# A change to a kernel

A Trainium2 kernel in raw Bass. Each change is traced through the code before it is run; then its result is given, and at the end why.

## The inputs

From the reference program:

~~~python
D_MODEL = 1024
BATCH = 1
SEQ = 512
DEPTH = 1
HEAD_DIM = 64
RET_HEADS = 8
DSA_HEADS = 8
RET_WIDTH = RET_HEADS * HEAD_DIM
DSA_WIDTH = DSA_HEADS * HEAD_DIM
MIX_WIDTH = RET_WIDTH + DSA_WIDTH
IDX_HEADS = 8
IDX_DIM = 64
TOPK_MAX = 256
RET_CHUNK = 128
Q_BLOCK = 128
D_FF = 2816
CONV_WIDTH = 3
ROPE_THETA = 10000.0
EPS = 1e-6
IN_SIZES = (RET_WIDTH, RET_WIDTH, RET_WIDTH, RET_WIDTH,
            DSA_WIDTH, HEAD_DIM, HEAD_DIM,
            IDX_HEADS * IDX_DIM, IDX_DIM, IDX_HEADS)
IN_WIDTH = 4 * RET_WIDTH + DSA_WIDTH + 2 * HEAD_DIM + IDX_HEADS * IDX_DIM + IDX_DIM + IDX_HEADS
DEPTH_2 = 2
N_A_LAYERS = DEPTH_2 // 2
N_B_LAYERS = DEPTH_2 - N_A_LAYERS
HGRN_EXPAND = 128
HGRN_HEADS = D_MODEL // HGRN_EXPAND
HGRN_DK = HGRN_EXPAND
HGRN_DV = D_MODEL // HGRN_HEADS
HGRN_D_KEY = HGRN_HEADS * HGRN_DK
HGRN_D_VAL = HGRN_HEADS * HGRN_DV
HGRN_CHUNK = 64
NSA_HEADS = 16
NSA_KV_HEADS = 4
NSA_GROUP = NSA_HEADS // NSA_KV_HEADS
N_BRANCH = 3
CMP_BLOCK = 32
def setup_inputs(seed=0):
    out = dict(first_inputs(seed))
    for name, value in second_inputs(seed + 1).items():
        if name != "x":
            out[name + "_2"] = value
    return out
def setup_inputs(seed=0):
    import zlib
    import numpy as np
    out = dict(_drawn_inputs(seed))
    spreads = {}
    factors = {'mix_norm_post': 3.308,
     'ffn_norm_pre': 3.174,
     'ffn_norm_post': 4.669,
     'conv_b': 6.691,
     'ada_b_2': 3.399,
     'norm_mix_2': 8.0,
     'norm_ffn_2': 8.0,
     'hgrn_out_norm_2': 8.0,
     'kv_ada_b_2': 8.0,
     'kv_norm_2': 27.059,
     'nsa_k_norm_2': 25.988,
     'cmp_pos_2': 30.129,
     'nsa_q_norm_2': 27.963}
    for name, (base, spread) in spreads.items():
        noise = np.random.default_rng([zlib.crc32(name.encode()), seed]).standard_normal(out[name].shape)
        drawn = base * np.exp(spread * noise) if base else spread * noise
        out[name] = __import__('jax').numpy.asarray(drawn.astype(out[name].dtype))
    for name, factor in factors.items():
        out[name] = (out[name] * factor).astype(out[name].dtype)
    return out
~~~

## The kernel

This version passes the check below. Parts that the changes do not touch are left out, as marked.

~~~python
from contextlib import ExitStack
import numpy as np
import concourse.bass as bass
from concourse import mybir
F32 = mybir.dt.float32
F32R = mybir.dt.float32r
I8 = mybir.dt.int8
ALU = mybir.AluOpType
ACT = mybir.ActivationFunctionType
AX = mybir.AxisListType.X
P = 128
S = 512
NT = S // P
D = 1024
KT = D // P
# ... lines 16 to 18 left out
DFF = 2816
FT = DFF // P
# ... lines 21 to 64 left out
def build(nc, io, out):
    ctx = ExitStack()
    with ctx:
# ... lines 68 to 71 left out
        ps = ctx.enter_context(nc.psum_tensor("ps", [P, 8, HALF], F32))
# ... lines 73 to 76 left out
        x_hi = over("x_hi", [P, KT, S], 0)
        x_lo = over("x_lo", [P, KT, S], KT * S + 19456)
# ... lines 79 to 85 left out
        x2_lo = over("x2_lo", [P, KT, S], KT * S + 16384)
        w2_hi = over("w2_hi", [P, 3, HALF], KT * S + 20480)
        w2_lo = over("w2_lo", [P, 3, HALF], KT * S + 20480 + 3 * HALF)
        xkv_hi = over("xkv_hi", [P, KT, S], KT * S + 23552)
# ... lines 90 to 135 left out
        def plan_bank(key, bank=None, counted=True):
# ... lines 137 to 144 left out
        def open_bank(key):
            b, _, free = bank_use[key]
            if free > 0:
                nc.tensor.wait_ge(FREE[b], free)
            return ps[:, b]
# ... lines 150 to 170 left out
        def unit(key, pieces, release, release_first=None):
# ... lines 172 to 176 left out
        def arrived(eng, key, halves=(0, 1)):
# ... lines 178 to 183 left out
        def columns(w, c0, n, at=0, width=None):
# ... lines 185 to 208 left out
        ADA = [(0, j) for j in range(6)] + [(1, j) for j in range(4)] + [(2, j) for j in range(2)] \
            + [(1, 4), (1, 5)] + [(2, j) for j in range(2, 6)] + [(4, j) for j in range(4)] + [(3, j) for j in range(6)]
        ADA_N = {mj: n for n, mj in enumerate(ADA)}
# ... lines 212 to 214 left out
        ada_down = {0: ADA[10:12], 1: ADA[22:26]}
        ADA_ROWS = [mj for mj in ADA if mj not in ada_down[0] + ada_down[1]]
        def ada_unit(m, j):
            unit(("ada", m, j), columns(ADA_W[m], j * HALF, HALF), ("sem", "acc_done", ADA_N[(m, j)] + 1),
                 ("sem", "acc_half", ADA_N[(m, j)] + 1))
# ... lines 220 to 223 left out
        def plan_piece(key, last_bank=None):
# ... lines 225 to 334 left out
        H_UNITS = [("hf", 0), ("hf", 1), ("hq", 0), ("hq", 1), ("hg", 0), ("hg", 1), ("hi", 0), ("hi", 1)]
        H_PIECES = [(key, k) for key in H_UNITS for k in range(KT)]
# ... lines 337 to 340 left out
        for key in H_UNITS:
# ... lines 342 to 364 left out
        N_UNITS = [("kvc", 0), ("kvs", 0), ("kvs", 1), ("nq", 0), ("nq", 1), ("nq", 2)]
        N_WIDTH = {key: 512 if key[0] != "nq" else (384, 384, 304)[key[1]] for key in N_UNITS}
        N_PIECES = [(key, k) for key in N_UNITS for k in range(KT)]
        N_LAG = KT + 2
        for key in N_UNITS:
# ... lines 370 to 496 left out
        vec_at, at = {}, 0
# ... lines 498 to 513 left out
        MOD_READY = {m: i + 1 for i, m in enumerate(MOD_ORDER)}
# ... lines 515 to 549 left out
                evacuated(eng, ("up", i, k // 2, 2 + k % 2))
        def tok_keys(name):
            return [(u, t, (name, u, t)) for u in range(2) for t in range(NT)]
        def down_keys(i):
            return [(u, t, ("down", i, 2 * t + u)) for u in range(2) for t in range(NT)]
# ... lines 555 to 561 stand in the diff
            order = [(half, t) for half in range(2) for t in range(NT)]
            PARTS.append(order if stage in HALF_FIRST else sorted(order, key=lambda part: part[1]))
            done = STAGE_DONE[-1] if STAGE_DONE else 0
            if stage not in FOLDED:
                for n, (half, t) in enumerate(PARTS[-1]):
                    X_DONE[stage, t, half] = done + (n + 1 if stage >= 2 else t + 1)
                done += 2 * NT if stage >= 2 else NT
            STAGE_DONE.append(done)
# ... lines 570 to 573 left out
        EARLY[2] = [((H_UNITS[0], k), H_UNITS[0], k * S, S) for k in range(3)]
        EARLY[4] = [((N_UNITS[0], k), N_UNITS[0], k * S, S) for k in range(3)]
        RET_HALVINGS = HD.bit_length() - 1
        OUT_N = {"mix1": 0, "mix3": 2}
        HELD = 3
        DOWN_ORDER = [(FT - 3, 0), (FT - 3, 1), (FT - 2, 0), (FT - 1, 0), (FT - 2, 1), (FT - 1, 1)]
# ... lines 580 to 585 left out
        def _(sp):
# ... lines 587 to 607 left out
            for n, (pieces, _) in enumerate(units):
# ... lines 609 to 621 left out
        @block.gpsimd
        def _(pool):
            g = nc.gpsimd
            g.memset(ones[:, :], 1.0).then_inc(s["ones_done"], 1)
            g.memset(av_tok[:, NT], 0.0).then_inc(s["zero_done"], 1)
# ... lines 627 to 633 stand in the diff
                if (name, t) == ("rk", 0):
                    for h in range(4, RH):
                        evacuated(pool, ("index", NT - 1, h))
                pool.wait_ge(s["rope_mul"], 2 * (i + 1))
                evacuated(pool, (name, t))
# ... lines 639 to 684 left out
            filled(pool, ("nq", 2, NT - 1))
# ... lines 686 to 702 left out
        def _(act):
# ... lines 704 to 712 left out
            def x_part_ready(stage, t, half):
                if stage in FOLDED:
                    evacuated(act, part_key(stage, half, t))
                else:
                    act.wait_ge(s["x_ready_v"], X_DONE[stage, t, half])
# ... lines 718 to 788 left out
            def norm_out(i):
                if i in MIXER_NORM:
# ... lines 791 to 793 left out
                    for kt in range(KT):
                        if kt >= 2:
                            act.wait_ge(s["x0_split"], KT * MIXER_NORM[i] + kt - 1)
                        p = filled(act, ("xT", i, kt))
                        a.activation(ada_acc[:, kt % 2], p, ACT.Identity, scale=gain[:, kt:kt + 1],
                                     bias=0.0 if shift is None else shift[:, kt:kt + 1]).then_inc(free(("xT", i, kt)), 1)
# ... lines 800 to 802 left out
                if i in FFN_NORM:
# ... lines 804 to 806 left out
                    for kt in range(KT):
                        if kt >= 4:
                            act.wait_ge(s["x_split"], (KT + FT) * FFN_NORM[i] + kt - 3)
                        p = filled(act, ("xT", i, kt))
                        a.activation(ftmp[:, kt % 4], p, ACT.Identity, scale=gain[:, kt:kt + 1],
                                     bias=0.0 if shift is None else shift[:, kt:kt + 1]).then_inc(free(("xT", i, kt)), 1)
# ... lines 813 to 815 left out
                for kt in range(KT):
                    if kt >= 2:
                        act.wait_ge(s["x4_split"], kt - 1)
# ... lines 819 to 823 left out
            def weight_gated(i, k):
                if i in FOLDS:
                    act.wait_ge(s["w_gated"], FT * FOLDS.index(i) + k + 1)
# ... lines 827 to 835 left out
            def out_parts(n, name):
                for kind, i in OUT_STEPS:
                    if kind == "x":
                        p = filled(act, (name, "T", i))
                        a.activation(x_hi[:, i], p, ACT.Copy).then_inc(s["out_hi"], 1)
# ... lines 841 to 853 left out
            def up_first(i, u):
                for q in range(4):
                    buf = ftmp[:, 4 * (u % 2) + q]
                    if i == 0:
# ... lines 858 to 860 left out
                        if u < 2 and q == 0:
                            act.wait_ge(s["x_split"], KT)
# ... lines 863 to 1013 left out
            def h_result(key, k):
                name, u = key
                if name != "hf":
                    if k < 4:
# ... lines 1018 to 1020 left out
                        a.activation(dst, p, ACT.Copy if name == "hi" else ACT.Silu).then_inc(free((name, u, k)), 1)
# ... lines 1022 to 1067 left out
            for i in range(HH + 3):
# ... lines 1069 to 1077 left out
                if i >= 3:
                    p = filled(act, ("mix2", "T", i - 3))
                    a.activation(x_hi[:, i - 3], p, ACT.Copy).then_inc(s["out_hi"], 1)
# ... lines 1081 to 1175 left out
        def _(dve):
# ... lines 1177 to 1185 left out
                v.tensor_scalar(XN[i][:, t], x_tok[:, t], stat[:, 8 + t:9 + t], None, ALU.mult).then_inc(s["xn_ready"], 1)
# ... lines 1187 to 1189 left out
            def norm(i):
# ... lines 1191 to 1196 left out
                if i in MIXER_NORM:
                    for kt in range(KT):
# ... lines 1199 to 1201 left out
                        v.tensor_copy(x_hi[:, kt], ada_acc[:, kt % 2]).then_inc(s["x0_hi"], 1)
                        dve.wait_ge(s["x0_hi"], KT * MIXER_NORM[i] + kt + 1)
                        v.tensor_tensor((x2_lo if i else x0_lo)[:, kt], ada_acc[:, kt % 2], x_hi[:, kt].bitcast(F32), ALU.subtract)\
                            .then_inc(s["x0_split"], 1)
                    return
                if i in FFN_NORM:
                    for kt in range(KT):
                        evacuated(dve, ("xT", i, kt))
                        v.tensor_copy(x_hi[:, kt], ftmp[:, kt % 4]).then_inc(s["whole_done"], 1)
                        dve.wait_ge(s["whole_done"], KT * FFN_NORM[i] + kt + 1)
                        v.tensor_tensor(x_lo[:, kt], ftmp[:, kt % 4], x_hi[:, kt].bitcast(F32), ALU.subtract)\
                            .then_inc(s["x_split"], 1)
# ... lines 1214 to 1216 left out
                for kt in range(KT):
                    dve.wait_ge(s["kv_staged"], kt + 1)
                    v.tensor_copy(xkv_hi[:, kt], ada_acc[:, kt % 2]).then_inc(s["x4_hi"], 1)
                    dve.wait_ge(s["x4_hi"], kt + 1)
                    v.tensor_tensor(xkv_lo[:, kt], ada_acc[:, kt % 2], xkv_hi[:, kt].bitcast(F32), ALU.subtract).then_inc(s["x4_split"], 1)
            def split_q(kt):
                evacuated(dve, ("xT", 4, kt))
                v.tensor_copy(x_hi[:, kt], q_stage[:, kt]).then_inc(s["x4_hi"], 1)
                dve.wait_ge(s["x4_hi"], KT + kt + 1)
                v.tensor_tensor(xq_lo[:, kt], q_stage[:, kt], x_hi[:, kt].bitcast(F32), ALU.subtract).then_inc(s["x4_split"], 1)
# ... lines 1227 to 1233 left out
            def y_added(stage, t):
# ... lines 1235 to 1239 left out
                v.scalar_tensor_tensor(x_tok[:, t], STAGE_Y[stage][:, t], stat[:, 24 + t:25 + t], x_tok[:, t], ALU.mult, ALU.add)\
                    .then_inc(s["x_ready_v"], 1)
# ... lines 1242 to 1257 left out
            def gate_weights(i, k):
                for half in range(2):
                    evacuated(dve, ("ada", 2 * i - 1, 4 + half))
                g0 = next(g for g, (k0, n) in enumerate(down_groups) if k0 <= k < k0 + n)
                k0, n = down_groups[g0]
                h, at = (k - k0) // (n // 2), (k - k0) % (n // 2)
                w = in_halves(arrived(dve, ("down", i, g0), (h,)), n // 2, PIECE)[:, h, at]
                v.tensor_tensor(w, w, row[:, 1, :], ALU.mult).then_inc(s["w_gated"], 1)
# ... lines 1266 to 1276 left out
            def gated_added(stage, half, t):
                evacuated(dve, part_key(stage, half, t))
                f = slice(half * HALF, (half + 1) * HALF)
                v.tensor_tensor(x_tok[:, t, f], x_tok[:, t, f], STAGE_Y[stage][:, t, f], ALU.add).then_inc(s["x_ready_v"], 1)
            def first_half(stage, tiles):
                for n, t in enumerate(tiles):
# ... lines 1283 to 1288 left out
                    if n == len(tiles) - 1:
                        gated_added(stage, 0, t)
            def post_gate(stage, m):
# ... lines 1292 to 1294 left out
                for t in range(NT):
                    if stage in FOLDED:
# ... lines 1297 to 1318 left out
            def out_parts(n, name):
                for kind, i in OUT_STEPS:
# ... lines 1321 to 1323 left out
                    else:
                        out_weight(name, i)
                        first_half(2 * n, FIRST_HALF_AFTER.get(i, ()))
            def out_low(n, name, i):
                dve.wait_ge(s["out_hi"], KT * n + i + 1)
                p = filled(dve, (name, "T", i))
                v.tensor_tensor(x_lo[:, i], p, x_hi[:, i].bitcast(F32), ALU.subtract).then_inc(free((name, "T", i)), 1)
            def out_weight(name, i):
                w = arrived(dve, (name, i // 4), ((i % 4) // 2,))
                low(((name, i // 4), i % 4), w[:, (i % 4) * PIECE:(i % 4 + 1) * PIECE])
# ... lines 1334 to 1339 stand in the diff
                acc = ada_held(m, j)
                if k == 0:
                    if n >= 2 and (m, j) in ADA_ROWS and ADA_ROWS.index((m, j)) >= 2:
                        filled(dve, ("ada",) + ADA_ROWS[ADA_ROWS.index((m, j)) - 2])
                    step(v.tensor_scalar(acc, w[:, 0], c_act[:, 0:1], None, ALU.mult))
                    return
                if k == 4:
                    dve.wait_ge(s["acc_half"], n + 1)
                else:
                    after()
                ins = v.scalar_tensor_tensor(acc, w[:, k], c_act[:, k:k + 1], acc, ALU.mult, ALU.add)
                if k == 3:
                    ins.then_inc(s["acc_half"], 1)
                elif k < KT - 1:
                    step(ins)
                else:
                    ins.then_inc(s["acc_done"], 1)
# ... lines 1357 to 1366 left out
            def ada_columns(i):
                dve.wait_ge(s["columns_in"], i + 1)
                p = ps[:, bank_use["xT", 2 * i + 2, KT - 1][0], (NT - 1) * P:]
                after()
                for n, (m, j) in enumerate(ada_down[i]):
                    ada_column(m, j, p[:, 4 * n:4 * n + 4], s["columns_out"] if n + 1 == len(ada_down[i]) else None)
                dve.wait_ge(s["columns_out"], i + 1)
                after()
                for m, j in ada_down[i]:
                    ada_gain(m, j)
            def ada_column(m, j, p, done):
                dst = mod[:, m, 1, 4 * j:4 * j + 4] if j < 2 else mod[:, m, 0, 4 * (j - 2):4 * (j - 1)]
                ins = v.tensor_tensor(dst, p, vec[:, BIAS + 24 * m + 4 * j:BIAS + 24 * m + 4 * j + 4], ALU.add)
                if done is None:
# ... lines 1381 to 1392 left out
            def low(key, src, to=w_lo, hi=w_hi):
# ... lines 1394 to 1399 left out
                v.tensor_tensor(to[:, n % depth, 0:width], src, hi[:, n % depth, 0:width].bitcast(F32), ALU.subtract).then_inc(s["lo_done"], 1)
# ... lines 1401 to 1403 left out
            def up_taps(i, u, tiles):
                for q in tiles:
# ... lines 1406 to 1427 left out
            def ffn(i):
                for u in range(FFN_UNITS):
# ... lines 1430 to 1438 left out
                    for mj in ada_after.get((i, u - 2), []):
                        ada_out(*mj)
                    for mj in ada_after.get((i, u), []):
                        ada_sum(*mj)
# ... lines 1443 to 1451 left out
                for u in (FFN_UNITS - 2, FFN_UNITS - 1):
                    for mj in ada_after.get((i, u), []):
                        ada_out(*mj)
                up_gated(i, FFN_UNITS - 1)
                for k in (FT - 2, FT - 1):
                    hid_ready(dve, i, k)
                for g, (k0, n) in enumerate(down_groups):
                    w = arrived(dve, ("down", i, g), (0,))
                    for k in range(k0, k0 + n):
                        if k == k0 + n // 2:
                            arrived(dve, ("down", i, g), (1,))
                        low(("down", i, k), in_halves(w, n // 2, PIECE)[:, (k - k0) // (n // 2), (k - k0) % (n // 2)],
                            *((w3_lo, w3_hi) if k == FT - 1 else (w_lo, w_hi)))
                        for kk in range(FT - HELD, FT) if k == FT - HELD else (k,) if 2 <= k < FT - HELD else ():
# ... lines 1466 to 1473 stand in the diff
                v.tensor_tensor(lo, hid[:, k], hi.bitcast(F32), ALU.subtract).then_inc(s["x_split"], 1)
            def rope(src, t, a, b, heads, read=None, elsewhere=False):
                cos, sin, nsin = [rope_t[:, i, t] for i in range(3)]
                sv = src.rearrange("p (h q d) -> p h q d", h=heads, q=2)
                av = a.rearrange("p (h q d) -> p h q d", h=heads, q=2)
# ... lines 1479 to 1487 left out
                if read is None:
# ... lines 1489 to 1545 left out
            def roped(k, t):
# ... lines 1547 to 1552 left out
                if name == "kk":
                    step(v.tensor_copy(av_tok[:, t], p[:, 64:128]))
                    step(v.tensor_scalar(iw[:, t], p[:, 192:200], (RH * HD) ** -0.5, None, ALU.mult))
                    for j, c in enumerate((0, 128)):
# ... lines 1557 to 1944 left out
        def _(pe):
            mm = nc.tensor.matmul
            tr = nc.tensor.transpose
            def keep_busy(b, n, t=0):
                for _ in range(n):
                    tr(b[:, t * P:(t + 1) * P], ident, ident)
            pe.wait_ge(s["ident_in"], 16)
            def vec_turn():
                pe.wait_ge(s["vec_rows_in"], 16 * len(VEC_ROWS))
                b = open_bank("vec")
                tr(b[:, 0:64], vec_rows, ident[0:64, 0:64]).then_inc(full("vec"), 1)
            def other_rows():
                pe.wait_ge(s["rows_in"], ROWS_IN)
                b = open_bank("vec2")
# ... lines 1959 to 1963 left out
            def turn(src, key):
                b = open_bank(key)
# ... lines 1966 to 1968 left out
            BUSY = {0: (15, 0, 0, 0), 1: (0, 26, 0, 0), 2: (0, 12, 4, 0), 3: (0, 0, 0, 0), 4: (0, 0, 0, 0), 5: (0, 0, 0, 0)}
            def norm(i):
                banks = [open_bank(("xT", i, kt)) for kt in range(4)]
                def tiles(t, kts):
                    for kt in kts:
                        ins = tr(banks[kt][:, t * P:(t + 1) * P], XN[i][:, t, kt * P:(kt + 1) * P], ident)
                        if t == NT - 1:
                            ins.then_inc(full(("xT", i, kt)), 1)
                for t in range(2):
                    keep_busy(banks[0], BUSY[i][t], t)
                    pe.wait_ge(s["xn_ready"], NT * i + t + 1)
                    tiles(t, range(4))
                if i == 0:
                    vec_turn()
                banks += [open_bank(("xT", i, kt)) for kt in range(4, KT)]
                for t in range(2):
                    tiles(t, range(4, KT))
                for t in range(2, NT):
                    keep_busy(banks[0], BUSY[i][t], t)
                    pe.wait_ge(s["xn_ready"], NT * i + t + 1)
                    tiles(t, range(KT))
            def norm_of_banks_freed_late(i):
                held, banks, last = i // 2 - 1, {}, NT - 1
                def opened(kts):
                    for kt in kts:
                        banks[kt] = open_bank(("xT", i, kt))
                def tiles(t, kts):
                    for kt in kts:
                        ins = tr(banks[kt][:, t * P:(t + 1) * P], XN[i][:, t, kt * P:(kt + 1) * P], ident)
                        if t == last:
                            ins.then_inc(full(("xT", i, kt)), 1)
# ... lines 2000 to 2022 stand in the diff
                ready(last)
                tiles(last, range(7))
                pe.wait_ge(s["columns_out"], held + 1)
                tiles(last, (7,))
            def split_piece(key, qs, bank_keys, bs, n, xl=x_lo, wh=w_hi, wl=w_lo, order=None, beside=None):
                for q, t in order or [(qs, t) for t in range(NT)]:
                    i = split_at[(key, q)]
                    if t == 0:
                        pe.wait_ge(s["lo_done"], i + 1)
                    hi, lo = [w[:, i % 2, 0:2 * n].rearrange("p (k n) -> p k n", k=2) for w in (wh, wl)]
                    c = slice(t * P, (t + 1) * P)
                    if q == 0:
                        bs[t] = open_bank(bank_keys[t])
                    for k in range(2):
                        b = bs[t][:, 0:n]
                        mm(b, x_hi[:, 2 * q + k, c], hi[:, k], start=((q, k) == (0, 0)), stop=False)
                        mm(b, x_hi[:, 2 * q + k, c], lo[:, k], start=False, stop=False)
                        ins = mm(b, xl[:, 2 * q + k, c], hi[:, k], start=False, stop=((q, k) == (3, 1)))
# ... lines 2041 to 2046 left out
            def ada_row(m, j):
                pe.wait_ge(s["acc_done"], ADA_N[(m, j)] + 1)
                pe.wait_ge(s["ones_done"], 1)
                b = open_bank(("ada", m, j))
                if j < 4:
                    ada_sums(m, j, b).then_inc(full(("ada", m, j)), 1)
                else:
                    mm(b, ones[:, :], ada_held(m, j), start=True, stop=True).then_inc(full(("ada", m, j)), 1)
            def ada_sums(m, j, b, at=0):
                for k in range(4):
                    ins = mm(b[:, at + k:at + k + 1], ada_held(m, j)[:, k * P:(k + 1) * P], ones[:, 0:1], start=True, stop=True)
                return ins
            def ffn(i):
                for u in range(FFN_UNITS):
                    keys = [("up", i, u, j) for j in range(4)]
                    bs = [None] * 4
# ... lines 2063 to 2079 stand in the diff
                            first, last = (q, k) == (0, 0), (q, k) == (3, 1)
                            mm(bs[j], wh[:, k, c], x_hi[:, 2 * q + k], start=first, stop=False)
                            mm(bs[j], wh[:, k, c], x_lo[:, 2 * q + k], start=False, stop=False)
                            ins = mm(bs[j], wl[:, k, c], x_hi[:, 2 * q + k], start=False, stop=last)
                            if last and j < 3:
                                ins.then_inc(full(keys[j]), 1)
                        if q < 3:
                            ins.then_inc(s["piece_done"], 1)
                    ins.then_inc(full(keys[3]), 1)
                    for mj in ada_after.get((i, u - 1), []):
                        ada_row(*mj)
                for mj in ada_after.get((i, FFN_UNITS - 1), []):
                    ada_row(*mj)
                bs = [None] * 8
                steps = [(k, t, half) for k in range(FT - HELD) for t in range(NT) for half in range(2)]
                steps += [(k, t, half) for k, t in DOWN_ORDER for half in range(2)]
                steps += [(k, t, half) for t in (2, 3) for half in range(2) for k in range(FT - HELD, FT)]
                for k, t, half in steps:
                    n = split_at[("down", i, k)]
                    if (t, half) == (0, 0):
                        pe.wait_ge(s["lo_done"], n + 1)
                        pe.wait_ge(s["x_split"], (KT + FT) * i + KT + k + 1)
# ... lines 2102 to 2104 left out
                    if k == 0:
                        bs[2 * t + half] = open_bank(("down", i, 2 * t + half))
                    b = bs[2 * t + half]
                    wh, wl = (w3_hi[:, 0], w3_lo[:, 0]) if k == FT - 1 else (w_hi[:, n % 2], w_lo[:, n % 2])
                    mm(b, hh[:, c], wh[:, f], start=(k == 0), stop=False)
                    mm(b, hh[:, c], wl[:, f], start=False, stop=False)
                    ins = mm(b, hl[:, c], wh[:, f], start=False, stop=(k == FT - 1))
                    if k == FT - 1:
# ... lines 2113 to 2115 left out
            def att_scores(name, j, pairs=(0, 1)):
                unit_of, n_units, _, _ = ATT[name]
                for i in [4 * j + 2 * pair for pair in pairs if 4 * j + 2 * pair < n_units]:
                    pair = [unit_of(i + q) for q in range(2)]
                    banks = [open_bank((name, "S", i + q)) for q in range(2)]
                    for q in range(2):
                        mm(banks[q][:, 0:pair[q]["n"]], pair[q]["q"], pair[q]["k"], start=True, stop=True)\
                            .then_inc(full((name, "S", i + q)), 1)
            def attention(name, turn_half, ahead=0):
                unit_of, n_units, (L, PB, PT, OT), base = ATT[name]
                for j in range(n_units // 4 + 2):
                    if j >= ahead:
                        att_scores(name, j)
                    for i in range(4 * j - 4, 4 * j):
                        if 0 <= i < n_units:
# ... lines 2131 to 2135 left out
                            b = ps[:, bank_use[key][0]] if second else open_bank(key)
# ... lines 2137 to 2141 left out
                    if j >= 3 and j % 2:
                        g = (j - 3) // 2
                        last = g == n_units // 8 - 1
                        if last:
                            turn_half(range(2))
                        b = open_bank((name, "B", g))
# ... lines 2148 to 2151 left out
                        if last:
                            turn_half(range(2, 4))
                    for i in (4 * j - 4, 4 * j - 2):
# ... lines 2155 to 2157 left out
                        b = open_bank((name, "O", i // 8)) if i % 8 == 0 else ps[:, bank_use[name, "O", i // 8][0]]
# ... lines 2159 to 2162 left out
                        for c in range(nb):
                            for q in range(2):
                                ins = mm(b[rows_of(q), slot * P:(slot + 1) * P], pair[q]["v"](c), PT[:, (i + q) % 4, c * P:(c + 1) * P],
# ... lines 2166 to 2168 left out
            def out_gemm(name, src, wait):
                keep_busy(open_bank((name, 0, 0)), 8)
                bs = [None] * NT
                gemm_piece(name, 0, 0, bs)
# ... lines 2173 to 2181 left out
            def piece_gemm(name, done=0, bs=None):
                for u in range(2):
                    if u or not done:
                        bs = [None] * NT
# ... lines 2186 to 2190 left out
            def index_scores(t, i):
# ... lines 2192 to 2197 left out
                banks = [open_bank(("index", t, h)) for h in (i - 1, i)]
                for h, b in zip((i - 1, i), banks):
                    r = rows_of(h % 2)
                    mm(b[:, 0:(t + 1) * P], T1["iq"][r, h // 2, t * P:(t + 1) * P], T1["kk"][r, 1, 0:(t + 1) * P],
                       start=True, stop=True).then_inc(full(("index", t, h)), 1)
            for k, q in P1_PIECES:
                name = P1_ORDER[k]
                if (k, q) == (0, 0):
                    keep_busy(open_bank((name, 0)), 14)
                if k == 0:
                    pe.wait_ge(s["x0_split"], 2 * q + 2)
                if q == 0:
                    bs = [None] * NT
                scores = (lambda i, t=q + 1: index_scores(t, i)) if k == INDEX_UNIT and q < NT - 1 else None
                split_piece(name, q, [(name, t) for t in range(NT)], bs, sum(c for _, c in P1[name]), x0_lo, w0_hi, w0_lo, beside=scores)
                if (k, q) == (0, 2):
                    other_rows()
                if k and P1_ORDER[k - 1] in ROPED:
# ... lines 2216 to 2221 left out
                    b = open_bank((before, "T", q))
# ... lines 2223 to 2229 left out
            for t in range(NT - 1):
                b = open_bank(("ret_kv", t))
                for g in range(4):
                    c = slice(g * P, (g + 1) * P)
                    ins = mm(b[:, c], rk_tok[:, t, c], rv_tok[:, t, c], start=True, stop=True)
# ... lines 2235 to 2238 left out
            for g in range(RH // 2):
                banks = [open_bank(("ret_s", 2 * g + q)) for q in range(2)]
                for m in range(NT):
                    c = slice(m * P, (m + 1) * P)
                    for q in range(2):
                        ins = mm(banks[q][:, c], T1["rk"][rows_of(q), g, c], T1["rq"][rows_of(q), g, c], start=True, stop=True)
# ... lines 2245 to 2248 left out
            obs = [open_bank(("ret_o", t)) for t in range(NT)]
            for h in range(RH):
                f = slice(h * HD, (h + 1) * HD)
                pe.wait_ge(s["decayed"], h + 1)
                for t in range(NT):
                    if t:
                        mm(obs[t][:, f], T1["rq"][:, h // 2, t * P:(t + 1) * P], ret_R[:, t - 1, f], start=True, stop=False)
                    ins = mm(obs[t][:, f], ret_sT[h][:, t * P:(t + 1) * P], rv_tok[:, t, f], start=(t == 0), stop=True)
# ... lines 2257 to 2272 left out
            def lev_products(lv, g):
# ... lines 2274 to 2282 left out
                open_bank(("lev", lv, g))
                if lv >= 5:
                    c = 1 << lv
                    for j in range(2):
                        for at in range(0, S, 2 * c):
                            r = at % P
                            ins = mm(ps[r:r + c, 4 + 2 * (g % 2) + j, at + c:at + 2 * c], HK[:, 2 * g + j, at:at + c],
                                     HQ[:, 2 * g + j, at + c:at + 2 * c], start=True, stop=True)
                    ins.then_inc(full(("lev", lv, g)), 1)
                    return
                for j in range(2):
                    for at in range(0, S, 32):
# ... lines 2295 to 2314 stand in the diff
                        else:
                            ins = mm(bs[j], x[:, k, c], w, start=start, stop=stop)
                    if k == KT - 1:
                        ins.then_inc(full((name, u, j)), 1)
                if k < KT - 1:
                    ins.then_inc(s["piece_done"], 1)
                after_piece = KT * H_UNITS.index(key) + k - LEV_FROM
                if after_piece >= 0:
                    lev_products(*LEV_GROUPS[after_piece])
            for lv, g in LEV_GROUPS[len(H_PIECES) - LEV_FROM:]:
                lev_products(lv, g)
            for u in range(2):
                for t in range(NT):
                    evacuated(pe, ("hi", u, t))
            for i in range(HH + 3):
                if i < HH:
# ... lines 2331 to 2334 left out
                    b = open_bank(("far", h, 0))
                    mm(b[:, 0:P], K[:, 0], Q[:, 1], start=True, stop=True)
                    mm(b[:, P:2 * P], K[:, 2], Q[:, 3], start=True, stop=True).then_inc(full(("far", h, 0)), 1)
                    b = open_bank(("far", h, 1))
                    mm(b[:, 0:P], k8[:, h], Q[:, 2], start=True, stop=True)
                    mm(b[:, P:2 * P], k8[:, h], q8[:, h], start=True, stop=True)
                    mm(b[:, 2 * P:3 * P], K[:, 1], Q[:, 2], start=True, stop=True)
                    mm(b[:, 3 * P:4 * P], K[:, 1], q8[:, h], start=True, stop=True).then_inc(full(("far", h, 1)), 1)
                if 1 <= i <= HH:
# ... lines 2344 to 2349 left out
                    b = open_bank(("ho", h))
                    for t in range(NT):
                        for m in range(t + 1):
                            w = diag[:, h, t * P:(t + 1) * P] if m == t else far[:, h % 4, FAR_AT[m, t]:FAR_AT[m, t] + P]
                            ins = mm(b[:, t * P:(t + 1) * P], w, v_tok[:, m, h * P:(h + 1) * P], start=(m == 0), stop=(m == t))
# ... lines 2355 to 2360 left out
                    if i > HH:
                        gemm_piece("mix2", 0, i - HH - 1, mix2_banks)
                    evacuated(pe, ("ho", i - 3))
                    turn(lambda t: v_tok[:, t, (i - 3) * P:(i - 2) * P], ("mix2", "T", i - 3))
            piece_gemm("mix2", 2, mix2_banks)
# ... lines 2366 to 2387 stand in the diff
                        else:
                            ins = mm(bs[j][:, 0:m], x[:, k, c], w, start=start, stop=stop)
                    if k == KT - 1:
                        ins.then_inc(full((name, u, j)), 1)
                if k < KT - 1:
# ... lines 2393 to 2396 left out
            for t in range(NT):
                pe.wait_ge(s["rope2_done"], t + 1)
                b = open_bank(("kT", t))
# ... lines 2400 to 2402 left out
            def cmp_first(kv, n):
                w = arrived(pe, ("cmp1", kv)).rearrange("p (r n) -> p r n", r=16)
                b = open_bank(("cmp1", kv, n))
                for r in range(16):
                    ins = mm(b[:, 0:4 * NCMP], w[:, r, n * P:(n + 1) * P], win[:, kv, r].rearrange("p h i -> p (h i)"),
                             start=(r == 0), stop=(r == 15))
                ins.then_inc(full(("cmp1", kv, n)), 1)
            def cmp_second():
# ... lines 2411 to 2414 left out
                b = open_bank("cmp2")
                for kv in range(2):
                    for kh in range(NSA_KV):
                        for n in range(2):
                            ins = mm(b[0:NCMP, kv * 256 + kh * HD:kv * 256 + (kh + 1) * HD], h1[:, kv, n, kh], w2_sb[:, kv, n, :],
                                     start=(n == 0), stop=(n == 1))
                ins.then_inc(full("cmp2"), 1)
            def cmp_turn():
                pe.wait_ge(s["cmp_tok"], 1)
                b = open_bank("cmpT")
# ... lines 2425 to 2427 left out
            def q_turn(i, parts=(0, 1), idle=0):
                for n in parts:
                    b = open_bank(("nT", i, n))
                    keep_busy(b, idle)
# ... lines 2432 to 2439 left out
            def cmp_scores(i):
# ... lines 2441 to 2444 left out
                b = open_bank(("cS", i))
                for g in range(4):
                    ins = mm(b[:, g * P:(g + 1) * P], qn_t[:, kp * 4 + g, t * P:(t + 1) * P],
# ... lines 2448 to 2465 left out
            for i in range(len(GROUPS) + 2):
# ... lines 2467 to 2470 left out
                if 1 <= i <= len(GROUPS):
                    pe.wait_ge(s["cmp_p"], i)
                    pe.wait_ge(s["keys_zero"], 1)
                    b = open_bank(("cT", i - 1))
# ... lines 2475 to 2516 left out
~~~

## The check

Each version is built for the chip and then run in the instruction-level simulator with its race detector on. The run must end, and the outputs must be finite and agree with the reference within bounds. A version can fail by a data race, a semaphore race, a deadlock, NaN or inf, wrong values, a read of memory that it has not written, or a refusal by the build. The simulator fills memory that was never written with NaN and refuses most reads of bytes that still belong to an earlier tile.

## Change 1, to the kernel above

~~~diff
--- before.py
+++ after.py
@@ -555,7 +555,7 @@
         STAGE_KEYS = [tok_keys("mix1"), down_keys(0), tok_keys("mix2"), down_keys(1), tok_keys("mix3"), down_keys(2)]
         STAGE_Y = [y1, yf, y2, yf, y3, yf]
         HALF_FIRST = (0, 2, 4)
-        FOLDED = (5,)
+        FOLDED = (3, 5)
         FOLDS = [stage // 2 for stage in FOLDED]
         PARTS, X_DONE, STAGE_DONE = [], {}, []
         for stage in range(6):
@@ -627,7 +627,10 @@
             def load_row(src, i, n):
                 pool.dma_start(row[:, i, :], src.partition_broadcast(P)).then_inc(s["row_in"], 16)
             def load_gate(m):
-                pool.wait_ge(s["x_ready_v"], STAGE_DONE[m])
+                if m in FOLDED:
+                    pool.wait_ge(s["w_gated"], FT)
+                else:
+                    pool.wait_ge(s["x_ready_v"], STAGE_DONE[m])
                 pool.dma_start(row[:, m % 2, :], io["ada_b_2"][m, 2 * D:3 * D].partition_broadcast(P)).then_inc(s[f"gate_row_in{m % 2}"], 16)
             for i, (name, t) in enumerate([(name, t) for name in ROPED if name != "kk" for t in range(NT)]):
                 n = NT * ROPED.index(name) + t
@@ -1334,6 +1337,14 @@
             def ada_sum(m, j):
                 for k in range(KT):
                     ada_term(m, j, k)
+            def ada_share(i, g, at):
+                held = ada_down.get(i, [])
+                if at >= 2 and g < len(held):
+                    for k in (0, 1) if at == 2 else (2, 3, 4):
+                        ada_term(*held[g], k)
+                if at == 0 and 1 <= g <= len(held):
+                    for k in (5, 6, 7):
+                        ada_term(*held[g - 1], k)
             def ada_term(m, j, k):
                 n = ADA_N[(m, j)]
                 w = arrived(dve, ("ada", m, j), (k // 4,)).rearrange("p (k n) -> p k n", k=KT)
@@ -1466,8 +1477,7 @@
                             hid_low(i, kk)
                         if i in FOLDS and k + 2 < FT:
                             gate_weights(i, k + 2)
-                    for mj in ada_down.get(i, [])[g:g + 1]:
-                        ada_sum(*mj)
+                        ada_share(i, g, k - k0)
             def hid_low(i, k):
                 dve.wait_ge(s["hid_hi"], FT * i + k + 1)
                 hi, lo = hid_parts(k)
@@ -2000,23 +2010,30 @@
                 def ready(t):
                     keep_busy(banks[7], BUSY[i][t], t)
                     pe.wait_ge(s["xn_ready"], NT * i + t + 1)
+                def column_sums(n):
+                    if n >= len(ada_down[held]):
+                        return
+                    mj = ada_down[held][n]
+                    pe.wait_ge(s["acc_done"], ADA_N[mj] + 1)
+                    ins = ada_sums(*mj, banks[7], last * P + 4 * n)
+                    if n + 1 == len(ada_down[held]):
+                        ins.then_inc(s["columns_in"], 1)
                 opened((7, 0, 1, 2))
                 ready(0)
                 tiles(0, (7, 0, 1, 2))
+                column_sums(0)
                 opened((3, 4))
                 tiles(0, (3, 4))
+                column_sums(1)
                 ready(1)
                 tiles(1, (7, 0, 1, 2, 3, 4))
+                column_sums(2)
                 opened((5,))
                 tiles(0, (5,))
                 tiles(1, (5,))
+                column_sums(3)
                 ready(2)
                 tiles(2, (7, 0, 1, 2, 3, 4, 5))
-                for n, mj in enumerate(ada_down[held]):
-                    pe.wait_ge(s["acc_done"], ADA_N[mj] + 1)
-                    keep_busy(banks[0], 2, last)
-                    ins = ada_sums(*mj, banks[7], last * P + 4 * n)
-                ins.then_inc(s["columns_in"], 1)
                 opened((6,))
                 for t in range(last):
                     tiles(t, (6,))
@@ -2063,17 +2080,24 @@
                     for q in range(4):
                         n = split_at[("up", i, u, q)]
                         if (u, q) == (0, 0):
-                            keep_busy(open_bank(keys[0]), 12)
+                            keep_busy(open_bank(keys[0]), 6)
                         pe.wait_ge(s["lo_done"], n + 1)
                         if u == 0 and q:
                             pe.wait_ge(s["x_split"], (KT + FT) * i + 2 * q + 2)
                         wh, wl = [w[:, n % 2].rearrange("p (k n) -> p k n", k=2) for w in (w_hi, w_lo)]
                         steps = [(j, k) for j in range(4) for k in range(2)]
                         if (u, q) == (0, 0):
-                            steps = [(j, k) for k in range(2) for j in range(4)]
+                            steps = [(j, 1) for j in range(4)]
+                            pe.wait_ge(s["whole_done"], KT * i + 1)
+                            for j in range(4):
+                                bs[j] = open_bank(keys[j])
+                                mm(bs[j], wh[:, 0, j * P:(j + 1) * P], x_hi[:, 0], start=True, stop=False)
+                                mm(bs[j], wl[:, 0, j * P:(j + 1) * P], x_hi[:, 0], start=False, stop=False)
+                            pe.wait_ge(s["x_split"], (KT + FT) * i + 1)
+                            for j in range(4):
+                                mm(bs[j], wh[:, 0, j * P:(j + 1) * P], x_lo[:, 0], start=False, stop=False)
+                            pe.wait_ge(s["x_split"], (KT + FT) * i + 2)
                         for j, k in steps:
-                            if (u, q) == (0, 0) and j == 0:
-                                pe.wait_ge(s["x_split"], (KT + FT) * i + k + 1)
                             if (q, k) == (0, 0):
                                 bs[j] = open_bank(keys[j])
                             c = slice(j * P, (j + 1) * P)
@@ -2295,20 +2319,28 @@
                         r, c = at % P, slice(at, at + 32)
                         ins = mm(ps[r:r + 32, 4 + 2 * (g % 2) + j, c], HK[:, 2 * g + j, c], HQ[:, 2 * g + j, c], start=True, stop=True)
                 ins.then_inc(full(("lev", lv, g)), 1)
-            keep_busy(open_bank((*H_UNITS[0], 0)), 12)
+            keep_busy(open_bank((*H_UNITS[0], 0)), 6)
             for key, k in H_PIECES:
                 name, u = key
                 n = split_at[(key, k)]
                 pe.wait_ge(s["lo_done"], n + 1)
-                pe.wait_ge(s["x0_split"], KT + k + 1)
                 hi, lo = w2_hi[:, n % 3], w2_lo[:, n % 3]
                 if k == 0:
                     bs = [None] * 4
+                at_once = ((hi, x_hi, True, False), (lo, x_hi, False, False), (hi, x2_lo, False, True))
+                if (key, k) == H_PIECES[0]:
+                    pe.wait_ge(s["x0_hi"], KT + 1)
+                    for j in range(4):
+                        bs[j] = open_bank((name, u, j))
+                        mm(bs[j], hi[:, j * P:(j + 1) * P], x_hi[:, 0], start=True, stop=False)
+                        mm(bs[j], lo[:, j * P:(j + 1) * P], x_hi[:, 0], start=False, stop=False)
+                    at_once = at_once[2:]
+                pe.wait_ge(s["x0_split"], KT + k + 1)
                 for j in range(4):
-                    if k == 0:
+                    if bs[j] is None:
                         bs[j] = open_bank((name, u, j))
                     c = slice(j * P, (j + 1) * P)
-                    for w, x, first, last in ((hi, x_hi, True, False), (lo, x_hi, False, False), (hi, x2_lo, False, True)):
+                    for w, x, first, last in at_once:
                         start, stop = first and k == 0, last and k == KT - 1
                         if name in ("hq", "hf"):
                             ins = mm(bs[j], w[:, c], x[:, k], start=start, stop=stop)
@@ -2366,22 +2398,30 @@
             norm(3)
             ffn(1)
             norm_of_banks_freed_late(4)
-            keep_busy(open_bank((*N_UNITS[0], 0)), 12)
+            keep_busy(open_bank((*N_UNITS[0], 0)), 6)
             for key, k in N_PIECES:
                 name, u = key
                 n = split_at[(key, k)]
                 pe.wait_ge(s["lo_done"], n + 1)
-                pe.wait_ge(s["x4_split"], (KT if name == "nq" else 0) + k + 1)
                 m = N_WIDTH[key]
                 hi, lo = w2_hi[:, n % 3, 0:m], w2_lo[:, n % 3, 0:m]
                 xh, xl = (x_hi, xq_lo) if name == "nq" else (xkv_hi, xkv_lo)
                 if k == 0:
                     bs = [None] * 4
+                at_once = ((hi, xh, True, False), (lo, xh, False, False), (hi, xl, False, True))
+                if (key, k) == N_PIECES[0]:
+                    pe.wait_ge(s["x4_hi"], 1)
+                    for j in range(4):
+                        bs[j] = open_bank((name, u, j))
+                        mm(bs[j], hi[:, j * P:(j + 1) * P], xkv_hi[:, 0], start=True, stop=False)
+                        mm(bs[j], lo[:, j * P:(j + 1) * P], xkv_hi[:, 0], start=False, stop=False)
+                    at_once = at_once[2:]
+                pe.wait_ge(s["x4_split"], (KT if name == "nq" else 0) + k + 1)
                 for j in range(4):
-                    if k == 0:
+                    if bs[j] is None:
                         bs[j] = open_bank((name, u, j))
                     c = slice(j * P, (j + 1) * P)
-                    for w, x, first, last in ((hi, xh, True, False), (lo, xh, False, False), (hi, xl, False, True)):
+                    for w, x, first, last in at_once:
                         start, stop = first and k == 0, last and k == KT - 1
                         if name == "kvc":
                             ins = mm(bs[j], w[:, c], x[:, k], start=start, stop=stop)
~~~

### Trace

1. The hunks, in order.
- H1: `FOLDED` becomes `(3, 5)`, so `FOLDS = [1, 2]`. This touches `X_DONE`, `STAGE_DONE`, `w_gated`, `row[:, 1]` and the weights `("down", 1, g)`.
- H2: `load_gate(m)` waits on `w_gated >= FT` for a folded m, then DMAs into `row[:, m % 2]`.
- H3 and H4: `ada_share` spreads the `ada_term` calls over the down loop. It touches `acc_half`, `acc_done` and `ada_held`.
- H5: `column_sums(n)` moves the `ada_sums` into bank 7 earlier and drops `keep_busy(banks[0], 2, last)`. It touches `columns_in`.
- H6: the first up piece issues its hi products before its lo products, with waits on `whole_done` and `x_split`.
- H7: the same split for the first H piece, with waits on `x0_hi` and `x0_split`.
- H8: the same split for the first N piece, with waits on `x4_hi` and `x4_split`.

2. H1, counts. Stage 3 is at or above 2, so it formerly added `2 * NT = 8` to `done`. The sequence was 4, 8, 16, 24, 32, 32 and is now 4, 8, 16, 16, 24, 24. `X_DONE[3, t, half]` no longer exists. `x_part_ready` branches on `FOLDED` before reading it, and `post_gate` has an `if stage in FOLDED` branch. The body of that branch is left out.

3. H1, `w_gated`. `FT = 2816 / 128 = 22`. `gate_weights(i, k + 2)` runs for k = 0..19, which gives pieces 2..21. The calls for pieces 0 and 1 would lie in the omitted lines 1443 to 1451. `weight_gated` waits for `FT * FOLDS.index(i) + k + 1`: 1..22 for i = 1 and 23..44 for i = 2. Only VectorE increments `w_gated` in the printed lines, and the Trainium skill, "PSUM — Partial Sum Buffer", gives that queue as strict FIFO, so each value names one instruction.

4. H1, the gate row for i = 1. `gate_weights(1, k)` waits for `evacuated(dve, ("ada", 1, 4 + half))`. Is `(1, 4)` produced before the down loop of ffn(1)? `ADA[10:12]` is `(2,0), (2,1)`, and `(1,4), (1,5)` sit at 12 and 13. The list continues with `(2,2..5)` at 14..17 and `(4,0..3)` at 18..21, and `ADA[22:26] = (3,0..3)` is `ada_down[1]`. The `acc_done` order therefore places 12 and 13 ahead of the down loop of ffn(1), which handles 22..25. No cycle appears in the printed lines. The evacuation into `row[:, 1]` is left out.

5. H2. For m = 3 the DMA writes `row[:, 1]`. Its readers under the fold are the 22 `v.tensor_tensor(w, w, row[:, 1, :], ALU.mult)` of ffn(1). The last of them raises `w_gated` to 22 on completion, so the wait covers all of them. The test `m in FOLDED` uses m as a stage number, as `STAGE_DONE[m]` already did. The calls to `load_gate` are left out. Does the wait block the Pool queue? It is released at k = 19 of the down loop. The old wait, `STAGE_DONE[3]`, came later still, after the stage ended.

6. H3 and H4, term order. `at = k - k0`. For `held[g]`, at = 2 gives k = 0 and 1, at = 3 gives k = 2, 3 and 4, and at = 0 of group g + 1 gives k = 5, 6 and 7. This works exactly only for groups of four pieces. A group of six would repeat terms 2 to 4 at at = 4 and 5 and raise `acc_half` twice more. `down_groups` is left out. `out_weight` uses four pieces per unit (`i // 4`), and 22 splits as five groups of four plus one of two. With that split, i = 1 runs g = 0..3 and finishes `held[3]` at g = 4, at = 0, and i = 0 finishes at g = 2. Each unit issues 0..7 once, and unit g ends before unit g + 1 starts. The group size is not established by printed lines.

7. H3, same-engine ordering of `acc`. Term 4 waits for `acc_half >= n + 1`, set by term 3. The other terms call `after()`, which pairs with `step()`. Between term 1 and term 2, `low`, `hid_low` and `gate_weights` now intervene, and the printed lines of these increment their own semaphores rather than calling `step`. `after()` therefore still refers to the previous term. Its body is left out.

8. H3, release timing. A unit's buffer is released by `acc_half` and `acc_done`, and `acc_done` for `held[g]` now comes after `arrived(dve, ("down", i, g + 1), (0,))`. With folding, `gate_weights(1, k + 2)` at at = 2 and 3 also needs both pieces 0 and 1 of group g + 1 before the ada unit is released. Would that down unit need the slot the ada unit holds? Placing the tail terms at at = 0 of the next group requires a ring that holds ada g and the first half of down g + 1 together. The ring depth and unit order are left out, so a deadlock here is neither shown nor excluded.

9. H5. `column_sums(n)` writes bank 7 at columns `384 + 4n + k`, up to 399. The transposes of tiles 0..2 write columns 0..383. Every one of these matmuls is a single `start=True, stop=True` product, so clearing the written-bits loses no sum, and the data of other columns stays. VectorE reads the columns after `columns_in`, which now fires before `tiles(1, ...)` for i = 2 (two sums) and before `tiles(2, (7, ...))` for i = 4. Can VectorE read bank 7 while TensorE still writes tile 1 or 2 into it? The Trainium skill, "PSUM — Partial Sum Buffer", states that different columns of one bank and quadrant still collide. The only printed wait on TensorE in `ada_columns` is `columns_in`. The protection depends on where `ada_columns` is called relative to the VectorE `xn_ready` increments, and that call is left out.

10. H5, following that suspicion. Previously `columns_in` came after `ready(2)`, so `ada_columns` had to follow `xn_ready` for t = 2 on VectorE, or the old version would have deadlocked. That increment only releases TensorE to run `tiles(2, (7, ...))`, whose first transpose writes bank 7 at columns 256..383. VectorE passes `columns_in` at once, since it was raised earlier, and reads columns 384 onward of the same bank. TensorE's next wait that depends on VectorE's read is `columns_out`, just before `tiles(last, (7,))`. VectorE's wait covers only the sums and the TensorE instructions before them. Nothing printed orders `tiles(2, (7,))` against the read, and the old placement of the increment after `tiles(2, ...)` was what did. The bytes are disjoint, but the bank is shared. An omitted wait could cover it only if the call sits after a dependency on a later TensorE instruction. `full` for kt = 7 cannot be that dependency, because it follows `columns_out`.

11. H6. `whole_done >= 8i + 1` follows the copy into `x_hi[:, 0]`. `x_split >= 30i + 1` covers `x_lo[:, 0]`, and `30i + 2` covers k = 1. The four banks are opened with `start=True`, and the steps `(j, 1)` have `first` false. The products are all still present.

12. H7 and H8. `x0_hi >= KT + 1` matches `KT * MIXER_NORM + kt + 1` for the second mixer norm at kt = 0. `x4_hi >= 1` follows the copy into `xkv_hi[:, 0]`. The operand order `mm(bs[j], w[:, c], x[:, k])` matches the `hf` and `kvc` branches, and `kvc` has m = 512. The remaining lo product has `start` false and waits on its split count. These two hunks hold.

13. Weighing. The strongest finding is step 10: a TensorE write and a VectorE read of bank 7 lose their only printed ordering. It would be met first at norm 2, ahead of any fold effect in ffn(1). It fails the check if the detector treats the shared bank as a conflict and no omitted wait intervenes. A slot deadlock (step 8) and repeated terms (step 6) are possible but rest on omitted lines. The forecast is a PSUM bank race.

Verdict before the run: it fails with a data race (chance of passing: 42 in 100).

### Result

The version failed with a data race.

~~~text
PsumBankConflict: PSUM bank conflict (core 0): DVE READ(ps) and the earlier PE WRITE(ps) both use PSUM bank 7, partitions 0-31, and nothing orders them: the earlier instruction is PE instruction #3096 and engine DVE is only synchronized with PE instructions through #3071.
Prior Instruction I-12669 :  PE Matmult wait:S[xn_ready]>=11 out=[dt.float32@ps_set+3840:[[4096, 128], [1, 128]]] in=[dt.float32@small_set:[[1152, 128], [1, 128]], dt.float32@arena_set+2944:[[28160, 128], [1, 128]]] start_tensor_calc=True stop_tensor_calc=True is_transpose=True tile_size=(128, 128) tile_position=(0, 0) 
Current Instruction I-5768 : DVE TensorTensor wait:S[dve_step]>=272 out=[dt.float32@mod_set+40:[[80, 128], [1, 4]]] in=[dt.float32@ps_set+3968:[[4096, 128], [1, 4]], dt.float32@vec_set+352:[[416, 128], [1, 4]]] op=AluOpType.add  update:S[dve_step]++1
~~~

## Trying a fix

Step 10 found it: `xn_ready>=11` is norm 2, tile 2; PE #3096 writes at 3840, bank 7 column 256, while DVE I-5768 reads at 3968, column 384. Its synchronization stops at #3071. `columns_in` must follow tile 2's transposes; the sums can stay early.

~~~diff
--- before.py
+++ after.py
@@ -2008,4 +2008,5 @@
                         if t == last:
                             ins.then_inc(full(("xT", i, kt)), 1)
+                    return ins
                 def ready(t):
                     keep_busy(banks[7], BUSY[i][t], t)
@@ -2016,7 +2017,5 @@
                     mj = ada_down[held][n]
                     pe.wait_ge(s["acc_done"], ADA_N[mj] + 1)
-                    ins = ada_sums(*mj, banks[7], last * P + 4 * n)
-                    if n + 1 == len(ada_down[held]):
-                        ins.then_inc(s["columns_in"], 1)
+                    ada_sums(*mj, banks[7], last * P + 4 * n)
                 opened((7, 0, 1, 2))
                 ready(0)
@@ -2034,5 +2033,5 @@
                 column_sums(3)
                 ready(2)
-                tiles(2, (7, 0, 1, 2, 3, 4, 5))
+                tiles(2, (7, 0, 1, 2, 3, 4, 5)).then_inc(s["columns_in"], 1)
                 opened((6,))
                 for t in range(last):
~~~

The increment now sits on the last transpose of the `tiles(2, (7, 0, 1, 2, 3, 4, 5))` call, behind every sum and every earlier bank 7 write. Only bank 6 and tile 3 of banks 0 to 6 follow before `columns_out`. One increment per call remains, in norms 2 and 4 alike, and the wait point matches the passing version. The weight ring and group sizes in ffn(1), together with the left-out readers of the folded stage, could still hide a second fault. Chance of passing: 80 in 100.

The patched version passed the check.

The pass confirms that the increment on the last transpose of that `tiles(2, ...)` call orders the read of bank 7; it cures the fault in the simulator (not run on a chip). The sums stay early, but the read's early release is given up. Of tile 2's transposes, the cause's "must follow" is needed only for those into bank 7, and only while they precede the wait for `columns_out`; every other bank 7 write before that wait needs the same order. Norm 4 shares the edited function. The forecast's ring and group sizes were left-out lines; no hunk was tested alone.

## Why change 1 failed

The deciding rule comes from the Trainium skill, "PSUM — Partial Sum Buffer": two engines must not use one bank and quadrant at once, even on disjoint columns. Before the change, `columns_in` followed `tiles(2, (7, 0, 1, 2, 3, 4, 5))` and so covered every earlier write to bank 7. On a chip, an overlap in time would raise `PSUM_COLLISION` and could corrupt the read (not run).

The trace in hindsight. The forecast was right. Step 10 decided it, and step 13 placed it correctly at norm 2. Steps 9 and 10 overlooked the 16 `keep_busy(banks[7], ...)` writes of norm 2, which the early increment left equally unordered; the patched version covers them too. Step 7 is false in "The other terms call `after()`": term 0 returns before reaching it. Steps 3 to 8 rested partly on left-out lines, and step 6 guessed groups of four. The message shows that no omitted wait covered the read. The patched version keeps `ada_share` and the fold and passes, so neither the failure from repeated terms (step 6) nor the slot deadlock (step 8) occurred in the simulator.

To carry over. When a semaphore increment that releases a PSUM read is moved earlier on TensorE, list every TensorE write to that bank between the new increment and the wait for the read's completion, filler transposes included. Disjoint columns in one bank and quadrant give no protection.
